# A change to a kernel

A Trainium2 kernel in Tile for eight cores. Each change is traced through the code before it is run; then its result is given, and at the end why.

## The inputs

From the reference program:

~~~python
D_MODEL = 1024
BATCH = 1
SEQ = 4096
DEPTH = 1
N_META = 16
RET_HEADS = 4
RET_WIDTH = D_MODEL // 2
RET_DV = RET_WIDTH // RET_HEADS
RET_DK = RET_DV // 2
RET_QK_WIDTH = RET_HEADS * RET_DK
CHUNK = 128
ROPE_BASE = 10000.0
POOL_WINDOWS = (2, 4, 8, 16)
POOL_GROUPS = len(POOL_WINDOWS)
POOL_WIDTH = D_MODEL // 2
POOL_CH = POOL_WIDTH // POOL_GROUPS
MIX_WIDTH = RET_WIDTH + POOL_WIDTH
IN_COLS = 2 * RET_QK_WIDTH + 2 * RET_WIDTH + POOL_WIDTH
N_GROUPS = 4
EXPERTS_PER_GROUP = 8
N_EXPERTS = N_GROUPS * EXPERTS_PER_GROUP
D_EXPERT = D_MODEL // 2
TOP_K = 2
MOE_BLOCK = 128
LN_EPS = 1e-5
GN_EPS = 1e-6
ALPHA = (2 * DEPTH) ** 0.25
BETA = (8 * DEPTH) ** -0.25
kernel_name = 'hybrid_retention_pool_hmoe'
_drawn_inputs = setup_float32
def setup_float32(seed: int = 0) -> dict:
    key = jax.random.key(0)
    ks = jax.random.split(key, 22)
    def nrm(k, shape, scale):
        return jax.random.normal(k, shape, jnp.float32) * scale
    return {
        'x': nrm(ks[0], (BATCH, SEQ, D_MODEL), 1.0),
        'meta_tokens': nrm(ks[1], (N_META, D_MODEL), 1.0),
        'ln_emb_g': 1.0 + nrm(ks[2], (D_MODEL,), 0.02),
        'ln_emb_b': nrm(ks[3], (D_MODEL,), 0.02),
        'w_in': nrm(ks[4], (DEPTH, D_MODEL, IN_COLS), D_MODEL ** -0.5),
        'pool_w': nrm(ks[5], (DEPTH, POOL_GROUPS, POOL_CH, POOL_CH), POOL_CH ** -0.5),
        'pool_b': nrm(ks[6], (DEPTH, POOL_GROUPS, POOL_CH), 0.01),
        'pool_scale': 1.0 + nrm(ks[7], (DEPTH, POOL_WIDTH), 0.02),
        'w_out': nrm(ks[8], (DEPTH, MIX_WIDTH, D_MODEL), BETA * MIX_WIDTH ** -0.5),
        'ln1_g': 1.0 + nrm(ks[9], (DEPTH, D_MODEL), 0.02),
        'ln1_b': nrm(ks[10], (DEPTH, D_MODEL), 0.02),
        'router_group_w': nrm(ks[11], (DEPTH, D_MODEL, N_GROUPS), D_MODEL ** -0.5),
        'router_group_b': nrm(ks[12], (DEPTH, N_GROUPS), 0.01),
        'router_expert_w': nrm(ks[13], (DEPTH, D_MODEL, N_EXPERTS), D_MODEL ** -0.5),
        'router_expert_b': nrm(ks[14], (DEPTH, N_EXPERTS), 0.01),
        'expert_w_gate': nrm(ks[15], (DEPTH, N_EXPERTS, D_MODEL, D_EXPERT), D_MODEL ** -0.5),
        'expert_w_up': nrm(ks[16], (DEPTH, N_EXPERTS, D_MODEL, D_EXPERT), D_MODEL ** -0.5),
        'expert_w_down': nrm(ks[17], (DEPTH, N_EXPERTS, D_EXPERT, D_MODEL), BETA * D_EXPERT ** -0.5),
        'ln2_g': 1.0 + nrm(ks[18], (DEPTH, D_MODEL), 0.02),
        'ln2_b': nrm(ks[19], (DEPTH, D_MODEL), 0.02),
    }
def setup_float32(seed=0):
    import zlib
    import numpy as np
    out = dict(_drawn_inputs(seed))
    spreads = {}
    factors = {'meta_tokens': 14.487,
     'pool_b': 7.91,
     'pool_scale': 5.467,
     'router_group_b': 19.037,
     'router_expert_b': 19.616,
     'ln2_g': 8.426,
     'ln2_b': 8.266,
     'ln_emb_b': 3.491}
    for name, (base, spread) in spreads.items():
        noise = np.random.default_rng([zlib.crc32(name.encode()), seed]).standard_normal(out[name].shape)
        drawn = base * np.exp(spread * noise) if base else spread * noise
        out[name] = __import__('jax').numpy.asarray(drawn.astype(out[name].dtype))
    for name, factor in factors.items():
        out[name] = (out[name] * factor).astype(out[name].dtype)
    return out
def setup_inputs():
    return {k: jnp.asarray(v).astype(jnp.bfloat16) for k, v in setup_float32(0).items()}
~~~

## The kernel

This version passes the check below. Parts that the changes do not touch are left out, as marked.

~~~python
import contextlib
import numpy as np
import ml_dtypes
import concourse.bass as bass
import concourse.tile as tile
from concourse import mybir
F32 = mybir.dt.float32
BF = mybir.dt.bfloat16
ALU = mybir.AluOpType
AF = mybir.ActivationFunctionType
AX = mybir.AxisListType
G8 = [list(range(8))]
P = 128
D = 1024
T = 4
NE = 32
ALPHA = 2.0 ** 0.25
# ... lines 18 to 20 left out
def _consts():
    c = {}
    h = np.arange(4)
    gam = 1.0 - 2.0 ** (-5.0 - h)
    inv = 10000.0 ** (-np.arange(32, dtype=np.float64) / 32)
    pos = np.arange(4112, dtype=np.float64)
    ang = (pos[:, None] * inv[None, :].astype(np.float32).astype(np.float64))
    cos, sin = np.cos(ang), np.sin(ang)
    cosf = np.concatenate([cos, cos], 1)
    sinf = np.concatenate([-sin, sin], 1)
    i = (pos - 16) % 128
    dq = gam[None, :] ** i[:, None]
    dk = gam[None, :] ** (-i[:, None]) * 0.125
    dec = np.concatenate([dq, dk], 1)
    full = np.stack([cosf[:, None, :] * dec[:, :, None], sinf[:, None, :] * dec[:, :, None]], 1)
    full = full.reshape(4112, 2, 512)
    c["rope"] = full[16:].reshape(4096, 1024).astype(NPBF)
    ext = np.zeros((32, 2, 256))
    ext[:16] = full[:16, :, 256:]
    c["rope_ext"] = ext.reshape(32, 512).astype(NPBF)
    wst = np.zeros((8, 128, 9, 2))
    for core in range(8):
        for half in range(2):
            for pair in range(2):
                g = gam[2 * pair + half]
                for cp in range(core):
                    wst[core, half * 64:half * 64 + 64, cp, pair] = g ** (512.0 * (core - 1 - cp))
                wst[core, half * 64:half * 64 + 64, 8, pair] = g ** (512.0 * core + 128.0)
    g128 = np.zeros((8, 128, 2))
    for half in range(2):
        for pair in range(2):
            g128[:, half * 64:half * 64 + 64, pair] = gam[2 * pair + half] ** 128.0
    em = np.zeros((8, 128, 2))
# ... lines 54 to 60 stand in the diff
            for back in range(w):
                j = ii - back
                v = 1.0 / w - (1.0 if back == 0 else 0.0)
                if j >= 0:
                    band[j, g, 0, ii] = v
                else:
                    band[128 + j, g, 1, ii] = v
                    band[32 + j, g, 2, ii] = v
    c["band"] = band.reshape(128, 4 * 3 * 128).astype(NPBF)
    m = np.zeros((128, 3, 128))
    jj, i2 = np.meshgrid(np.arange(128), np.arange(128), indexing="ij")
    m[:, 0] = (i2 >= jj)
    m[:, 1] = np.eye(128)
    m[:, 2] = (jj < i2)
    c["m128"] = m.reshape(128, 384).astype(NPBF)
    return c
class Ctx:
    pass
def load_consts(k):
    nc, cp = k.nc, k.cpool
    cs = _consts()
    k.dram = {n: nc.inline_tensor(v, name="c_" + n) for n, v in cs.items()}
    pid = k.pid
    k.mhalf = cp.tile([P, 4], F32, name="mhalf")
    nc.vector.memset(k.mhalf[:], -0.5)
    k.m128 = cp.tile([P, 3, 128], BF, name="m128")
    nc.sync.dma_start(out=k.m128[:], in_=k.dram["m128"][:, :].rearrange("p (a b) -> p a b", a=3))
    k.causal, k.ident, k.tri = k.m128[:, 0], k.m128[:, 1], k.m128[:, 2]
# ... lines 89 to 124 stand in the diff
        k.bc[n] = t_
    k.pool_w = k.apool.tile([P, 4, 128], BF, name="pool_w")
    nc.scalar.dma_start(out=k.pool_w[:], in_=k.ins["pool_w"][0].rearrange("g c d -> c g d"))
    k.w_out = k.apool.tile([P, 8, D], BF, name="w_out")
    nc.scalar.dma_start(out=k.w_out[:], in_=k.ins["w_out"][0].rearrange("(k p) c -> p k c", p=128))
    k.rw = cp.tile([P, 8, 36], BF, name="rw")
    nc.scalar.dma_start(out=k.rw[:, :, 0:4], in_=k.ins["router_group_w"][0].rearrange("(k p) c -> p k c", p=128))
    nc.scalar.dma_start(out=k.rw[:, :, 4:36], in_=k.ins["router_expert_w"][0].rearrange("(k p) c -> p k c", p=128))
# ... lines 133 to 138 stand in the diff
    for j in range(width // 512):
        nc.vector.bn_stats(out=st[:n, j], in_=src[j] if isinstance(src, list) else src[:, j * 512:(j + 1) * 512])
    mv = k.small.tile([P, 2], F32, name="mv")
    nc.vector.bn_aggr(out=mv[:n], in_=st[:n].rearrange("p a b -> p (a b)"))
    rs = k.small.tile([P, 2], F32, name="rs")
    nc.gpsimd.tensor_scalar(rs[:n, 0:1], mv[:n, 1:2], eps, None, ALU.add)
    nc.gpsimd.tensor_tensor(rs[:n, 0:1], rs[:n, 0:1], k.mhalf[:n, 0:1], ALU.pow)
    nc.vector.scalar_tensor_tensor(rs[:n, 1:2], mv[:n, 0:1], -1.0, rs[:n, 0:1], ALU.mult, ALU.mult)
    return mv, rs
def embed_tile(k, src, n, hT, off, res):
    nc = k.nc
    mv, rs = ln_stats(k, src, n, 1e-5)
    xn = k.work.tile([P, D], BF, name="xn")
    nc.vector.tensor_scalar(xn[:n], src, mv[:n, 0:1], rs[:n, 0:1], ALU.subtract, ALU.mult)
    pt = k.ptr.tile([P, 8, 128], BF, name="tr")
    for j in range(8):
        nc.tensor.transpose(pt[:, j, :n], xn[:n, j * 128:(j + 1) * 128], k.ident[:n, :n])
    for j in range(8):
        if j % 2:
            nc.vector.tensor_scalar(hT[:, j, off:off + n], pt[:, j, :n], k.cols[:, j:j + 1], k.cols[:, 8 + j:9 + j], ALU.mult, ALU.add)
        else:
            nc.scalar.activation(hT[:, j, off:off + n], pt[:, j, :n], AF.Identity, bias=k.cols[:, 8 + j:9 + j], scale=k.cols[:, j:j + 1])
    if res is not None:
        nc.gpsimd.tensor_tensor(res, xn[:n], k.bc["ln_emb_g"][:n], ALU.mult)
        nc.gpsimd.tensor_tensor(res, res, k.bc["ln_emb_b"][:n], ALU.add)
def proj(k, hT, off, n, a, b):
    nc = k.nc
    ps = k.pmm.tile([P, 512], F32, name="mm")
    for j in range(8):
        nc.tensor.matmul(ps[:n, :b - a], lhsT=hT[:, j, off:off + n], rhs=k.w_in[:, j, a:b], start=(j == 0), stop=(j == 7))
    return ps
def rope(k, ps, n, nh, tab, out):
    nc = k.nc
    w = nh * 64
    a = k.work.tile([P, 512], BF, name="ra")
    b = k.work.tile([P, 512], BF, name="rb_")
    nc.vector.tensor_tensor(a[:n, :w], ps[:n, :w], tab[:, 0, :], ALU.mult)
    pv = ps[:n, :w].rearrange("p (h s d) -> p h s d", s=2, d=32)
    bv = b[:n, :w].rearrange("p (h s d) -> p h s d", s=2, d=32)
    tv = tab[:, 1, :].rearrange("p (h s d) -> p h s d", s=2, d=32)
    for s in range(2):
        nc.vector.tensor_tensor(bv[:, :, s, :], pv[:, :, 1 - s, :], tv[:, :, s, :], ALU.mult)
    nc.gpsimd.tensor_tensor(out, a[:n, :w], b[:n, :w], ALU.add)
def phase_a(k):
    nc = k.nc
    cp = k.cpool
    pt = k.ptr.tile([P, 8, 128], BF, name="tr")
    nc.tensor.transpose(pt[:, 0, :24], k.rows[:, :], k.ident[:24, :24])
    k.cols = k.apool.tile([P, 32], F32, name="cols")
    nc.vector.tensor_copy(k.cols[:, 0:24], pt[:, 0, :24])
    nc.vector.tensor_tensor(k.cols[:, 24:28], k.cols[:, 16:20], k.cols[:, 20:24], ALU.mult)
# ... lines 190 to 204 stand in the diff
    ke = k.apool.tile([32, 256], BF, name="ke")
    rope(k, proj(k, hTe, 0, 32, 256, 512), 32, 4, k.rope_ext, ke[:])
    ve = k.apool.tile([32, 512], BF, name="ve")
    nc.scalar.copy(ve[:], proj(k, hTe, 0, 32, 512, 1024)[:32])
    kvm = k.pmm.tile([P, 512], F32, name="mm")
    for h in range(4):
        o = 64 * (h % 2)
        nc.tensor.matmul(kvm[o:o + 64, (h // 2) * 128:(h // 2) * 128 + 128], lhsT=ke[:16, h * 64:h * 64 + 64], rhs=ve[:16, h * 128:h * 128 + 128], start=True, stop=True)
    kvms = k.apool.tile([P, 2, 128], F32, name="kvms")
    nc.vector.tensor_copy(kvms[:], kvm[:, 0:256].rearrange("p (a b) -> p a b", a=2))
    kvs = []
    for t in range(T):
        qk_t = k.apool.tile([P, 512], BF, name=f"qk{t}")
        rope(k, proj(k, hT, t * 128, P, 0, 512), P, 8, k.rope[:, t], qk_t[:])
        qk.append(qk_t)
        v_t = k.apool.tile([P, 512], BF, name=f"v{t}")
        nc.scalar.copy(v_t[:], proj(k, hT, t * 128, P, 512, 1024)[:])
        v.append(v_t)
        kv = k.pmm.tile([P, 512], F32, name="mm")
        for h in range(4):
            o = 64 * (h % 2)
            nc.tensor.matmul(kv[o:o + 64, (h // 2) * 128:(h // 2) * 128 + 128], lhsT=qk_t[:, 256 + h * 64:320 + h * 64], rhs=v_t[:, h * 128:h * 128 + 128], start=True, stop=True)
        kv_s = k.apool.tile([P, 2, 128], F32, name=f"kv{t}")
        nc.scalar.copy(kv_s[:], kv[:, 0:256].rearrange("p (a b) -> p a b", a=2))
        kvs.append(kv_s)
    loc = k.apool.tile([P, 2, 128], F32, name="loc")
    for t in range(T):
        for pr in range(2):
            g = pc[:, 18 + pr:19 + pr]
            if t == 0:
                nc.gpsimd.tensor_scalar(loc[:, pr], kvs[0][:, pr], g, None, ALU.mult)
# ... lines 236 to 245 stand in the diff
        nc.vector.tensor_scalar(R[:, pr], kvms[:, pr], pc[:, 16 + pr:17 + pr], None, ALU.mult)
        for c in range(8):
            nc.vector.scalar_tensor_tensor(R[:, pr], every[:, c, pr], pc[:, 2 * c + pr:2 * c + pr + 1], R[:, pr], ALU.mult, ALU.add)
    ue = k.apool.tile([32, 512], BF, name="ue")
    nc.scalar.copy(ue[:], proj(k, hTe, 0, 32, 1536, 2048)[:32])
    for t in range(T):
        u_t = k.apool.tile([P, 512], BF, name=f"u{t}")
        nc.scalar.copy(u_t[:], proj(k, hT, t * 128, P, 1536, 2048)[:])
        u.append(u_t)
        s_t = k.apool.tile([P, 512], BF, name=f"sg{t}")
        nc.scalar.activation(s_t[:], proj(k, hT, t * 128, P, 1024, 1536)[:], AF.Silu)
        sg.append(s_t)
    k.qz = []
    for i in range(2):
        qz = k.apool.tile([P, 2, 2, 128], BF, name=f"qz{i}")
        nc.gpsimd.memset(qz[:], 0.0)
        k.qz.append(qz)
    mixT = k.apool.tile([P, 8, 512], BF, name="mixT")
    for t in range(T):
        ts = slice(t * 128, t * 128 + 128)
        pp = k.pmm.tile([P, 512], F32, name="mm")
        for g in range(4):
            cs = slice(g * 128, g * 128 + 128)
            nc.tensor.matmul(pp[:, cs], lhsT=u[t][:, cs], rhs=k.band[:, g, 0], start=True, stop=False)
            if t == 0:
                nc.tensor.matmul(pp[:, cs], lhsT=ue[:, cs], rhs=k.band[:32, g, 2], start=False, stop=True)
            else:
                nc.tensor.matmul(pp[:, cs], lhsT=u[t - 1][96:128, cs], rhs=k.band[96:128, g, 1], start=False, stop=True)
        pT = k.work.tile([P, 512], BF, name="pT")
        nc.scalar.copy(pT[:], pp[:])
        p2 = k.pmm.tile([P, 512], F32, name="mm")
        for g in range(4):
            cs = slice(g * 128, g * 128 + 128)
            nc.tensor.matmul(p2[:, cs], lhsT=k.pool_w[:, g], rhs=pT[:, cs], start=True, stop=True)
        for g in range(4):
            nc.scalar.activation(mixT[:, 4 + g, ts], p2[:, g * 128:g * 128 + 128], AF.Identity, bias=k.cols[:, 24 + g:25 + g], scale=k.cols[:, 20 + g:21 + g])
        pt = k.ptr.tile([P, 8, 128], BF, name="tr")
        for j in range(4):
            nc.tensor.transpose(pt[:, j], qk[t][:, j * 128:j * 128 + 128], k.ident)
        kT = k.work.tile([P, 2, 128], BF, name="kT")
        nc.vector.tensor_copy(kT[:], pt[:, 2:4])
        qz = k.qz[t % 2]
        nc.scalar.copy(qz[0:64, :, 0], pt[0:64, 0:2])
        nc.vector.tensor_copy(qz[64:128, :, 1], pt[64:128, 0:2])
        sc = k.pmm.tile([P, 512], F32, name="mm")
        for pr in range(2):
            nc.tensor.matmul(sc[:, pr * 256:pr * 256 + 256], lhsT=kT[:, pr], rhs=qz[:, pr].rearrange("p a b -> p (a b)"), start=True, stop=True)
        sT = k.work.tile([P, 4, 128], BF, name="sT")
        nc.vector.tensor_tensor(sT[:], sc[:].rearrange("p (h i) -> p h i", h=4), k.causal.unsqueeze(1).broadcast_to([P, 4, 128]), ALU.mult)
        Rb = k.work.tile([P, 2, 128], BF, name="Rb")
        nc.gpsimd.tensor_copy(Rb[:], R[:])
        ro = k.pmm.tile([P, 512], F32, name="mm")
        for h in range(4):
            o = 64 * (h % 2)
            hs = slice(h * 128, h * 128 + 128)
            nc.tensor.matmul(ro[:, hs], lhsT=sT[:, h], rhs=v[t][:, hs], start=True, stop=False)
            nc.tensor.matmul(ro[:, hs], lhsT=qz[:, h // 2, h % 2], rhs=Rb[:, h // 2], start=False, stop=True)
        if t < T - 1:
            for pr in range(2):
                nc.gpsimd.tensor_tensor(R[:, pr], R[:, pr], kvs[t][:, pr], ALU.add)
                nc.gpsimd.tensor_scalar(R[:, pr], R[:, pr], pc[:, 18 + pr:19 + pr], None, ALU.mult)
        st = k.small.tile([P, 4, 6], F32, name="gst")
        mv = k.small.tile([P, 4, 2], F32, name="gmv")
        for h in range(4):
            nc.vector.bn_stats(out=st[:, h], in_=ro[:, h * 128:h * 128 + 128])
            nc.vector.bn_aggr(out=mv[:, h], in_=st[:, h])
        rs = k.small.tile([P, 4], F32, name="grs")
        nc.gpsimd.tensor_scalar(rs[:], mv[:, :, 1], 1e-6, None, ALU.add)
        nc.gpsimd.tensor_tensor(rs[:], rs[:], k.mhalf[:], ALU.pow)
        rn = k.work.tile([P, 512], BF, name="rn")
        for h in range(4):
            hs = slice(h * 128, h * 128 + 128)
            nc.vector.tensor_scalar(rn[:, hs], ro[:, hs], mv[:, h, 0:1], rs[:, h:h + 1], ALU.subtract, ALU.mult)
        nc.vector.tensor_tensor(rn[:], rn[:], sg[t][:], ALU.mult)
        pt = k.ptr.tile([P, 8, 128], BF, name="tr")
# ... lines 321 to 327 stand in the diff
        for j in range(2):
            po = k.pmm.tile([P, 512], F32, name="mm")
# ... lines 330 to 342 stand in the diff
    xn = k.work.tile([P, D], BF, name="xn")
    nc.scalar.activation(xn[:], x1[:], AF.Identity, bias=rs[:, 1:2], scale=rs[:, 0:1])
# ... lines 345 to 471 stand in the diff
~~~

## The check

Each version is built for the chip and then run in the instruction-level simulator with its race detector on. The run must end, and the outputs must be finite and agree with the reference within bounds. A version can fail by a data race, a semaphore race, a deadlock, NaN or inf, wrong values, a read of memory that it has not written, or a refusal by the build. The simulator fills memory that was never written with NaN and refuses most reads of bytes that still belong to an earlier tile. Tile gives a tile its slot at its first write; tiles of one tag take their slots in the order in which the code first writes them, while other ready work may be reordered; a deadlock over slots is found when the kernel is built.

## Change 1, to the kernel above

~~~diff
--- before.py
+++ after.py
@@ -54,7 +54,7 @@
     em[:, :16, 1] = 1.0
     em[0, 16:32, 1] = 1.0
     em[1:, 16:32, 0] = 1.0
-    c["percore"] = np.concatenate([wst.reshape(8, 128, 18), g128, em], 2).reshape(8 * 128, 22).astype(np.float32)
+    c["percore"] = np.concatenate([wst.reshape(8, 128, 18), g128, em, np.broadcast_to(np.arange(8.0)[:, None, None], (8, 128, 1))], 2).reshape(8 * 128, 23).astype(np.float32)
     band = np.zeros((128, 4, 3, 128))
     for g, w in enumerate((2, 4, 8, 16)):
         for ii in range(128):
@@ -89,36 +89,40 @@
     k.xt = []
     x = k.ins["x"]
     for t in range(T):
-        xt = k.apool.tile([P, D], BF, name=f"x{t}")
+        xt = k.big.tile([P, D], BF, name=f"x{t}", offset=(32 + 2 * t) * 1024)
         nc.sync.dma_start(out=xt[:], in_=x[0, bass.ds(pid * 512 + t * 128, 128), :])
         k.xt.append(xt)
-    k.xa = k.apool.tile([32, D], BF, name="xa")
-    k.xb = k.apool.tile([32, D], BF, name="xb")
+    k.xa = k.big.tile([32, D], BF, name="xa", offset=56 * 1024)
+    k.xb = k.big.tile([32, D], BF, name="xb", offset=58 * 1024)
     mt = k.ins["meta_tokens"]
     hb = k.hbase
     for half in range(2):
         nc.sync.dma_start(out=k.xa[16 * half:16 * half + 16], in_=x[0, bass.ds(hb, 16), :])
         nc.scalar.dma_start(out=k.xb[16 * half:16 * half + 16], in_=mt[:, :])
-    k.percore = k.apool.tile([P, 22], F32, name="percore")
+    k.percore = k.cpool.tile([P, 23], F32, name="percore")
     nc.sync.dma_start(out=k.percore[:], in_=k.dram["percore"][bass.ds(pid * 128, 128), :])
+    k.me = k.percore[:, 22:23]
     k.rows = k.apool.tile([24, 128], BF, name="rows")
     nc.scalar.dma_start(out=k.rows[0:8], in_=k.ins["ln_emb_g"][:].rearrange("(k p) -> k p", p=128))
     nc.scalar.dma_start(out=k.rows[8:16], in_=k.ins["ln_emb_b"][:].rearrange("(k p) -> k p", p=128))
     nc.scalar.dma_start(out=k.rows[16:20], in_=k.ins["pool_b"][0])
     nc.scalar.dma_start(out=k.rows[20:24], in_=k.ins["pool_scale"][0].rearrange("(k p) -> k p", p=128))
-    k.w_in = k.apool.tile([P, 8, 2048], BF, name="w_in")
+    k.w_in = k.big.tile([P, 8, 2048], BF, name="w_in", offset=0)
     wi = k.ins["w_in"][0].rearrange("(k p) c -> p k c", p=128)
     for (a, b) in ((256, 512), (512, 1024), (0, 256), (1536, 2048), (1024, 1536)):
         nc.sync.dma_start(out=k.w_in[:, :, a:b], in_=wi[:, :, a:b])
     k.rope_ext = k.apool.tile([32, 2, 256], BF, name="rope_ext")
     nc.scalar.dma_start(out=k.rope_ext[:], in_=k.dram["rope_ext"][:, :].rearrange("p (a b) -> p a b", a=2))
-    k.rope = k.apool.tile([P, T, 2, 512], BF, name="rope")
+    k.rope = k.big.tile([P, T, 2, 512], BF, name="rope", offset=48 * 1024)
     nc.scalar.dma_start(out=k.rope[:], in_=k.dram["rope"][bass.ds(pid * 512, 512), :].rearrange("(t p) (a b) -> p t a b", p=128, a=2))
     k.band = k.apool.tile([P, 4, 3, 128], BF, name="band")
     nc.scalar.dma_start(out=k.band[:], in_=k.dram["band"][:, :].rearrange("p (a b c) -> p a b c", a=4, b=3))
     k.bc = {}
     for n in ("ln_emb_g", "ln_emb_b", "ln1_g", "ln1_b", "ln2_g", "ln2_b"):
-        t_ = cp.tile([P, D], BF, name="bc_" + n)
+        if n.startswith("ln_emb"):
+            t_ = k.big.tile([P, D], BF, name="bc_" + n, offset=(60 if n[-1] == "g" else 62) * 1024)
+        else:
+            t_ = cp.tile([P, D], BF, name="bc_" + n)
         src = k.ins[n]
         src = src[:] if len(src.shape) == 1 else src[0]
         nc.scalar.dma_start(out=t_[:], in_=src.partition_broadcast(128))
@@ -133,6 +137,14 @@
     k.rb = cp.tile([P, 36], BF, name="rb")
     nc.scalar.dma_start(out=k.rb[:, 0:4], in_=k.ins["router_group_b"][0].partition_broadcast(128))
     nc.scalar.dma_start(out=k.rb[:, 4:36], in_=k.ins["router_expert_b"][0].partition_broadcast(128))
+def load_experts(k):
+    nc, pid = k.nc, k.pid
+    k.wg = k.big.tile([P, 32, 512], BF, name="wg", offset=64 * 1024)
+    k.wu = k.big.tile([P, 32, 512], BF, name="wu", offset=32 * 1024)
+    k.wd = k.big.tile([P, 16, 1024], BF, name="wd", offset=0)
+    for t_, n, kk in ((k.wg, "expert_w_gate", 8), (k.wd, "expert_w_down", 4), (k.wu, "expert_w_up", 8)):
+        for g in range(4):
+            nc.sync.dma_start(out=t_[:, g * kk:(g + 1) * kk], in_=k.ins[n][0, bass.ds(pid + 8 * g, 1)].rearrange("e (k p) c -> p (e k) c", p=128))
 def ln_stats(k, src, n, eps, width=D):
     nc = k.nc
     st = k.small.tile([P, width // 512, 6], F32, name="st")
@@ -190,15 +202,15 @@
     for n in ("ln_emb_g", "ln_emb_b"):
         nc.gpsimd.tensor_scalar(k.bc[n][:], k.bc[n][:], ALPHA, None, ALU.mult)
     pc = k.percore
-    xe = k.work.tile([32, D], BF, name="xe")
+    xe = k.xa
     nc.vector.tensor_scalar(k.xb[:], k.xb[:], pc[:32, 21:22], None, ALU.mult)
     nc.vector.scalar_tensor_tensor(xe[:], k.xa[:], pc[:32, 20:21], k.xb[:], ALU.mult, ALU.add)
     hTe = k.apool.tile([P, 8, 32], BF, name="hTe")
     embed_tile(k, xe[:], 32, hTe, 0, None)
-    hT = k.apool.tile([P, 8, 512], BF, name="hT")
+    hT = k.big.tile([P, 8, 512], BF, name="hT", offset=40 * 1024)
     res = []
     for t in range(T):
-        r = k.apool.tile([P, D], BF, name=f"res{t}")
+        r = cp.tile([P, D], BF, name=f"res{t}")
         embed_tile(k, k.xt[t][:], P, hT, t * 128, r[:])
         res.append(r)
     qk, v, u, sg = [], [], [], []
@@ -236,10 +248,12 @@
             else:
                 nc.gpsimd.tensor_tensor(loc[:, pr], loc[:, pr], kvs[t][:, pr], ALU.add)
                 nc.gpsimd.tensor_scalar(loc[:, pr], loc[:, pr], g, None, ALU.mult)
-    every = k.apool.tile([P, 8, 2, 128], F32, name="every_st")
+    every = k.apool.tile([P, 8, 2, 128], BF, name="every_st")
+    locb = k.apool.tile([P, 2, 128], BF, name="locb")
+    nc.gpsimd.tensor_copy(locb[:], loc[:])
     with tc_collective(k, [every[:]]) as cc:
         (s,) = cc.sems
-        inc = cc.remote_dma_broadcast_einops(every[:], loc[:], remote_sem=s, repeat="R p a b -> S p R a b")
+        inc = cc.remote_dma_broadcast_einops(every[:], locb[:], remote_sem=s, repeat="R p a b -> S p R a b")
         cc.wait_inc(s, inc, acquire=[every[:]])
     R = k.apool.tile([P, 2, 128], F32, name="Rst")
     for pr in range(2):
@@ -321,7 +335,8 @@
         for h in range(4):
             nc.tensor.transpose(pt[:, h], rn[:, h * 128:h * 128 + 128], k.ident)
         nc.vector.tensor_copy(mixT[:, 0:4, ts], pt[:, 0:4])
-    k.h1, k.h1T = [], cp.tile([P, 8, 512], BF, name="h1T")
+    k.h1 = []
+    k.lg = k.cpool.tile([P, T, 36], F32, name="lg")
     for t in range(T):
         ts = slice(t * 128, t * 128 + 128)
         x1 = k.work.tile([P, D], F32, name="x1")
@@ -330,13 +345,19 @@
             for kk in range(8):
                 nc.tensor.matmul(po[:], lhsT=mixT[:, kk, ts], rhs=k.w_out[:, kk, j * 512:j * 512 + 512], start=(kk == 0), stop=(kk == 7))
             nc.vector.tensor_tensor(x1[:, j * 512:j * 512 + 512], po[:], res[t][:, j * 512:j * 512 + 512], ALU.add)
-        h1 = cp.tile([P, D], BF, name=f"h1_{t}")
+        h1 = res[t]
         layer_norm(k, x1, h1, "ln1_g", "ln1_b")
         k.h1.append(h1)
         pt = k.ptr.tile([P, 8, 128], BF, name="tr")
         for j in range(8):
             nc.tensor.transpose(pt[:, j], h1[:, j * 128:j * 128 + 128], k.ident)
-        nc.vector.tensor_copy(k.h1T[:, :, ts], pt[:])
+        h1T = k.work.tile([P, 8, 128], BF, name="h1T")
+        nc.vector.tensor_copy(h1T[:], pt[:])
+        ps = k.pmm.tile([P, 512], F32, name="mm")
+        for j in range(8):
+            nc.tensor.matmul(ps[:, :36], lhsT=h1T[:, j], rhs=k.rw[:, j], start=(j == 0), stop=(j == 7))
+        nc.vector.tensor_tensor(k.lg[:, t], ps[:, :36], k.rb[:], ALU.add)
+        k.ag_h1(t)
 def layer_norm(k, x1, out, g, b):
     nc = k.nc
     mv, rs = ln_stats(k, x1, P, 1e-5)
@@ -345,127 +366,350 @@
     nc.vector.tensor_tensor(xn[:], xn[:], k.bc[g][:], ALU.mult)
     nc.gpsimd.tensor_tensor(out[:], xn[:], k.bc[b][:], ALU.add)
 def router(k):
-    nc, cp = k.nc, k.cpool
-    lg = cp.tile([P, T, 36], F32, name="lg")
-    for t in range(T):
-        ps = k.pmm.tile([P, 512], F32, name="mm")
-        for j in range(8):
-            nc.tensor.matmul(ps[:, :36], lhsT=k.h1T[:, j, t * 128:t * 128 + 128], rhs=k.rw[:, j], start=(j == 0), stop=(j == 7))
-        nc.vector.tensor_tensor(lg[:, t], ps[:, :36], k.rb[:], ALU.add)
-    g = cp.tile([P, T, 8], F32, name="g8")
+    nc, mp = k.nc, k.mpool
+    lg = k.lg
+    g = mp.tile([P, T, 8], F32, name="g8")
     nc.vector.memset(g[:], -3.0e38)
     nc.vector.tensor_copy(g[:, :, 0:4], lg[:, :, 0:4])
-    gm = cp.tile([P, T, 8], F32, name="gm")
-    gi = cp.tile([P, T, 8], mybir.dt.uint32, name="gi")
+    gm = mp.tile([P, T, 8], F32, name="gm")
+    gi = mp.tile([P, T, 8], mybir.dt.uint32, name="gi")
     for t in range(T):
         nc.vector.max_with_indices(gm[:, t], gi[:, t], g[:, t])
-    k.gif = cp.tile([P, T], F32, name="gif")
+    k.gif = mp.tile([P, T], F32, name="gif")
     nc.vector.tensor_copy(k.gif[:], gi[:, :, 0])
-    d = cp.tile([P, T, 4], F32, name="gd")
+    d = mp.tile([P, T, 4], F32, name="gd")
     nc.vector.tensor_tensor(d[:], lg[:, :, 0:4], gm[:, :, 0:1].broadcast_to([P, T, 4]), ALU.subtract)
-    th = cp.tile([P, T, 4], F32, name="gth")
+    th = mp.tile([P, T, 4], F32, name="gth")
     nc.scalar.activation(th[:], d[:], AF.Tanh, scale=0.5)
-    den = cp.tile([P, T, 4], F32, name="gden")
+    den = mp.tile([P, T, 4], F32, name="gden")
     nc.vector.tensor_scalar(den[:], th[:], -1.0, 1.0, ALU.mult, ALU.add)
     nc.vector.reciprocal(den[:], den[:])
     nc.vector.scalar_tensor_tensor(th[:], th[:], 1.0, den[:], ALU.add, ALU.mult)
-    gs = cp.tile([P, T], F32, name="gs")
+    gs = mp.tile([P, T], F32, name="gs")
     nc.vector.tensor_reduce(gs[:], th[:], AX.X, ALU.add)
-    gp = cp.tile([P, T], F32, name="gp")
+    gp = mp.tile([P, T], F32, name="gp")
     nc.vector.reciprocal(gp[:], gs[:])
-    sel = cp.tile([P, T, 8], F32, name="sel")
+    sel = mp.tile([P, T, 8], F32, name="sel")
     nc.vector.memset(sel[:], 0.0)
-    oh = cp.tile([P, T, 4], F32, name="goh")
-    tmp = cp.tile([P, T, 8], F32, name="seltmp")
+    oh = mp.tile([P, T, 4], F32, name="goh")
+    tmp = mp.tile([P, T, 8], F32, name="seltmp")
     for gg in range(4):
         nc.vector.tensor_scalar(oh[:, :, gg], k.gif[:], float(gg), None, ALU.is_equal)
         nc.vector.tensor_tensor(tmp[:], lg[:, :, 4 + 8 * gg:12 + 8 * gg], oh[:, :, gg:gg + 1].broadcast_to([P, T, 8]), ALU.mult)
         nc.vector.tensor_tensor(sel[:], sel[:], tmp[:], ALU.add)
-    em = cp.tile([P, T, 8], F32, name="em")
-    ei = cp.tile([P, T, 8], mybir.dt.uint32, name="ei")
+    em = mp.tile([P, T, 8], F32, name="em")
+    ei = mp.tile([P, T, 8], mybir.dt.uint32, name="ei")
     for t in range(T):
         nc.vector.max_with_indices(em[:, t], ei[:, t], sel[:, t])
-    k.eif = cp.tile([P, T, 2], F32, name="eif")
+    k.eif = mp.tile([P, T, 2], F32, name="eif")
     nc.vector.tensor_copy(k.eif[:], ei[:, :, 0:2])
-    dd = cp.tile([P, T], F32, name="edd")
+    dd = mp.tile([P, T], F32, name="edd")
     nc.vector.tensor_tensor(dd[:], em[:, :, 0], em[:, :, 1], ALU.subtract)
-    t2 = cp.tile([P, T], F32, name="et2")
+    t2 = mp.tile([P, T], F32, name="et2")
     nc.scalar.activation(t2[:], dd[:], AF.Tanh, scale=0.5)
-    k.w12 = cp.tile([P, T, 2], F32, name="w12")
+    k.w12 = mp.tile([P, T, 2], F32, name="w12")
     nc.vector.tensor_scalar(k.w12[:, :, 0], t2[:], 0.5, 0.5, ALU.mult, ALU.add)
     nc.vector.tensor_scalar(k.w12[:, :, 1], t2[:], -0.5, 0.5, ALU.mult, ALU.add)
     nc.vector.tensor_tensor(k.w12[:], k.w12[:], gp[:].unsqueeze(2).broadcast_to([P, T, 2]), ALU.mult)
 def tc_collective(k, outs):
     return k.tc.collective(replica_groups=G8, shared_outs=outs, sems=1)
-def moe_dense(k):
-    nc, cp = k.nc, k.cpool
-    wd_ = cp.tile([P, T, 32], F32, name="wdense")
-    e1 = cp.tile([P, T, 2], F32, name="eabs")
-    nc.vector.scalar_tensor_tensor(e1[:], k.gif[:].unsqueeze(2).broadcast_to([P, T, 2]), 8.0, k.eif[:], ALU.mult, ALU.add)
-    it = cp.tile([P, 32], F32, name="iota32")
-    nc.gpsimd.iota(it[:], pattern=[[1, 32]], base=0, channel_multiplier=0, allow_small_or_imprecise_dtypes=True)
-    for t in range(T):
-        tmp = k.small.tile([P, 32], F32, name="wdt")
-        nc.vector.tensor_scalar(tmp[:], it[:], e1[:, t, 0:1], k.w12[:, t, 0:1], ALU.is_equal, ALU.mult)
-        nc.vector.tensor_scalar(wd_[:, t], it[:], e1[:, t, 1:2], k.w12[:, t, 1:2], ALU.is_equal, ALU.mult)
-        nc.vector.tensor_tensor(wd_[:, t], wd_[:, t], tmp[:], ALU.add)
-    acc = []
-    for t in range(T):
-        a = k.wpool.tile([P, D], F32, name=f"acc{t}", bufs=1)
-        nc.vector.tensor_scalar(a[:], k.h1[t][:], ALPHA, None, ALU.mult)
-        acc.append(a)
-    for e in range(NE):
-        wg = k.wpool.tile([P, 8, 512], BF, name="wg")
-        wu = k.wpool.tile([P, 8, 512], BF, name="wu")
-        wd = k.wpool.tile([P, 4, 1024], BF, name="wd")
-        nc.sync.dma_start(out=wg[:], in_=k.ins["expert_w_gate"][0, e].rearrange("(k p) c -> p k c", p=128))
-        nc.sync.dma_start(out=wu[:], in_=k.ins["expert_w_up"][0, e].rearrange("(k p) c -> p k c", p=128))
-        nc.sync.dma_start(out=wd[:], in_=k.ins["expert_w_down"][0, e].rearrange("(k p) c -> p k c", p=128))
-        aT = k.work.tile([P, 4, 512], BF, name="aT")
-        for c in range(4):
-            pg = k.pmm.tile([P, 512], F32, name="mm")
-            for j in range(8):
-                nc.tensor.matmul(pg[:], lhsT=wg[:, j, c * 128:c * 128 + 128], rhs=k.h1T[:, j], start=(j == 0), stop=(j == 7))
-            pu = k.pmm.tile([P, 512], F32, name="mm")
-            for j in range(8):
-                nc.tensor.matmul(pu[:], lhsT=wu[:, j, c * 128:c * 128 + 128], rhs=k.h1T[:, j], start=(j == 0), stop=(j == 7))
-            sgt = k.work.tile([P, 512], BF, name="sgt")
-            nc.scalar.activation(sgt[:], pg[:], AF.Silu)
-            nc.vector.tensor_tensor(aT[:, c], sgt[:], pu[:], ALU.mult)
-        for t in range(T):
+CAP = 208
+NR = 3
+NB = 12
+I32 = mybir.dt.int32
+def route(k):
+    nc, cp, mp = k.nc, k.cpool, k.mpool
+    pay = mp.tile([P, T, 4], BF, name="pay")
+    nc.vector.memset(pay[:], 0.0)
+    nc.vector.tensor_copy(pay[:, :, 0], k.gif[:])
+    nc.vector.tensor_copy(pay[:, :, 1:3], k.eif[:])
+    pt = k.ptr.tile([P, 8, 128], BF, name="tr")
+    nc.tensor.transpose(pt[:16, 0], pay[:].rearrange("p a b -> p (a b)"), k.ident)
+    payT = mp.tile([16, 128], BF, name="payT")
+    nc.vector.tensor_copy(payT[:], pt[:16, 0])
+    every = mp.tile([16, 8, 128], BF, name="every_r")
+    with tc_collective(k, [every[:]]) as cc:
+        (s,) = cc.sems
+        inc = cc.remote_dma_broadcast_einops(every[:], payT[:], remote_sem=s, repeat="R p f -> S p R f")
+        cc.wait_inc(s, inc, acquire=[every[:]])
+    def iota(name, pattern, base=0, cm=0):
+        n = 1
+        for _, c in pattern:
+            n *= c
+        t_ = mp.tile([P, n], F32, name=name)
+        nc.gpsimd.iota(t_[:], pattern=pattern, base=base, channel_multiplier=cm, allow_small_or_imprecise_dtypes=True)
+        return t_
+    k.i128 = iota("i128", [[1, 128]])
+    k.i128b = mp.tile([P, 128], BF, name="i128b")
+    nc.gpsimd.tensor_copy(k.i128b[:], k.i128[:])
+    i8 = k.i128[:, 0:8]
+    own_base = iota("own_base", [[CAP, 8], [0, 4]])
+    tile_i = iota("tile_i", [[1, 32]])
+    part_i = iota("part_i", [[0, 32]], cm=1)
+    ones = mp.tile([P, 128], BF, name="ones")
+    nc.gpsimd.memset(ones[:], 1.0)
+    onesf = mp.tile([P, 128], F32, name="onesf")
+    nc.gpsimd.memset(onesf[:], 1.0)
+    O = mp.tile([P, 2, T, 8], BF, name="O")
+    for j in range(2):
+        nc.vector.tensor_tensor(O[:, j], k.eif[:, :, j:j + 1].broadcast_to([P, T, 8]), i8.unsqueeze(1).broadcast_to([P, T, 8]), ALU.is_equal)
+    Os = mp.tile([P, T, 8], BF, name="Os")
+    nc.vector.tensor_tensor(Os[:], O[:, 0], O[:, 1], ALU.add)
+    ps = k.pmm.tile([P, 512], F32, name="mm")
+    nc.tensor.matmul(ps[:, 0:32], lhsT=k.tri, rhs=Os[:].rearrange("p a b -> p (a b)"), start=True, stop=True)
+    nc.tensor.matmul(ps[:, 32:64], lhsT=ones[:], rhs=Os[:].rearrange("p a b -> p (a b)"), start=True, stop=True)
+    rk = mp.tile([P, T, 8], F32, name="rk")
+    pre = mp.tile([P, T, 8], F32, name="rkpre")
+    tot = mp.tile([P, T, 8], F32, name="rktot")
+    nc.vector.tensor_copy(tot[:], ps[:, 32:64].rearrange("p (a b) -> p a b", a=T))
+    nc.vector.memset(pre[:, 0], 0.0)
+    for t in range(1, T):
+        nc.vector.tensor_tensor(pre[:, t], pre[:, t - 1], tot[:, t - 1], ALU.add)
+    nc.vector.tensor_tensor(rk[:], ps[:, 0:32].rearrange("p (a b) -> p a b", a=T), pre[:], ALU.add)
+    recv = mp.tile([P, 2, T], F32, name="recv")
+    tm = mp.tile([P, T, 8], F32, name="rtm")
+    rd = mp.tile([P, 2, T], F32, name="rrd")
+    for j in range(2):
+        nc.vector.tensor_tensor(tm[:], O[:, j], rk[:], ALU.mult)
+        nc.vector.tensor_reduce(recv[:, j], tm[:], AX.X, ALU.add)
+    nc.vector.tensor_scalar(rd[:], recv[:], float(CAP), 7.0 * CAP, ALU.is_ge, ALU.mult)
+    tm2 = mp.tile([P, 2, T], F32, name="rtm2")
+    nc.vector.tensor_scalar(tm2[:], recv[:], 2.0 * CAP, 7.0 * CAP, ALU.is_ge, ALU.mult)
+    nc.vector.tensor_tensor(recv[:], recv[:], rd[:], ALU.add)
+    nc.vector.tensor_tensor(recv[:], recv[:], tm2[:], ALU.add)
+    for j in range(2):
+        nc.vector.scalar_tensor_tensor(recv[:, j], k.eif[:, :, j], float(CAP), recv[:, j], ALU.mult, ALU.add)
+    k.recv_i = mp.tile([P, 2, T], I32, name="recv_i")
+    nc.vector.tensor_copy(k.recv_i[:], recv[:])
+    pt = k.ptr.tile([P, 8, 128], BF, name="tr")
+    for c in range(8):
+        nc.tensor.transpose(pt[:, c, 0:16], every[:, c], k.ident[:16, :16])
+    rt = mp.tile([P, 8, 16], F32, name="rt")
+    nc.vector.tensor_copy(rt[:], pt[:, :, 0:16])
+    rv = rt[:].rearrange("p c (t v) -> p (c t) v", v=4)
+    gv, i1, i2 = rv[:, :, 0], rv[:, :, 1], rv[:, :, 2]
+    me = k.me[:, 0:1]
+    A = mp.tile([P, 32], F32, name="A")
+    nc.vector.tensor_scalar(A[:], i1, me, None, ALU.is_equal)
+    nc.vector.scalar_tensor_tensor(A[:], i2, me, A[:], ALU.is_equal, ALU.add)
+    MA = mp.tile([P, 5, 32], BF, name="MA")
+    for g in range(4):
+        nc.vector.scalar_tensor_tensor(MA[:, g], gv, float(g), A[:], ALU.is_equal, ALU.mult)
+    nc.vector.tensor_copy(MA[:, 4], A[:])
+    ps = k.pmm.tile([P, 512], F32, name="mm")
+    MAf = MA[:].rearrange("p a b -> p (a b)")
+    nc.tensor.matmul(ps[:, 0:160], lhsT=k.tri, rhs=MAf, start=True, stop=True)
+    nc.tensor.matmul(ps[:, 256:416], lhsT=ones[:], rhs=MAf, start=True, stop=True)
+    tot = mp.tile([P, 5, 32], F32, name="tot")
+    nc.vector.tensor_copy(tot[:], ps[:, 256:416].rearrange("p (a b) -> p a b", a=5))
+    sinc = mp.tile([P, 4, 32], F32, name="sinc")
+    nc.vector.tensor_tensor_scan(sinc[:].rearrange("p a b -> p (a b)"), onesf[:], tot[:, 0:4].rearrange("p a b -> p (a b)"), 0.0, ALU.mult, ALU.add)
+    n4 = mp.tile([P, 4], F32, name="n4")
+    nc.vector.tensor_reduce(n4[:], tot[:, 0:4], AX.X, ALU.add)
+    ni = mp.tile([P, 4], I32, name="ni")
+    nc.vector.tensor_scalar(ni[:], n4[:], 127.0, None, ALU.add)
+    nc.vector.tensor_scalar(ni[:], ni[:], 7, None, ALU.arith_shift_right)
+    nb = mp.tile([P, 4], F32, name="nb")
+    nc.vector.tensor_copy(nb[:], ni[:])
+    nbc = mp.tile([P, 4], F32, name="nbc")
+    nc.vector.tensor_tensor_scan(nbc[:], onesf[:, 0:4], nb[:], 0.0, ALU.mult, ALU.add)
+    adj = mp.tile([P, 4], F32, name="adj")
+    nc.vector.tensor_tensor(adj[:], nbc[:], nb[:], ALU.subtract)
+    nc.vector.tensor_scalar(adj[:], adj[:], 128.0, None, ALU.mult)
+    nc.vector.tensor_tensor(adj[:], adj[:], n4[:], ALU.add)
+    nc.vector.tensor_tensor(adj[:], adj[:], sinc[:, :, 31], ALU.subtract)
+    sl = mp.tile([P, 4, 32], F32, name="sl")
+    nc.vector.tensor_tensor(sl[:], sinc[:], tot[:, 0:4], ALU.subtract)
+    nc.vector.tensor_tensor(sl[:], sl[:], ps[:, 0:128].rearrange("p (a b) -> p a b", a=4), ALU.add)
+    nc.vector.tensor_tensor(sl[:], sl[:], adj[:].unsqueeze(2).broadcast_to([P, 4, 32]), ALU.add)
+    nc.vector.tensor_tensor(sl[:], sl[:], MA[:, 0:4], ALU.mult)
+    slot = mp.tile([P, 32], F32, name="slot")
+    nc.vector.tensor_reduce(slot[:], sl[:].rearrange("p a b -> p b a"), AX.X, ALU.add)
+    nc.vector.scalar_tensor_tensor(slot[:], A[:], -1.0, slot[:], ALU.add, ALU.add)
+    sli = mp.tile([P, 32], I32, name="sli")
+    nc.vector.tensor_copy(sli[:], slot[:])
+    hi_i = mp.tile([P, 2, 32], I32, name="hi_i")
+    nc.vector.tensor_scalar(hi_i[:, 0], sli[:], 7, None, ALU.arith_shift_right)
+    nc.vector.tensor_scalar(hi_i[:, 1], sli[:], 127, None, ALU.bitwise_and)
+    k.hl = mp.tile([P, 2, 32], BF, name="hl")
+    nc.vector.tensor_copy(k.hl[:], hi_i[:])
+    ta = tot[:, 4].rearrange("p (o t) -> p o t", t=4)
+    pa = mp.tile([P, 8, 4], F32, name="pa")
+    nc.gpsimd.memset(pa[:, :, 0:1], 0.0)
+    for t in range(1, 4):
+        nc.gpsimd.tensor_tensor(pa[:, :, t], pa[:, :, t - 1], ta[:, :, t - 1], ALU.add)
+    rr = mp.tile([P, 32], F32, name="rr")
+    nc.vector.tensor_tensor(rr[:], ps[:, 128:160], pa[:].rearrange("p o t -> p (o t)"), ALU.add)
+    r1 = mp.tile([P, 32], F32, name="rr1")
+    r2 = mp.tile([P, 32], F32, name="rr2")
+    nc.gpsimd.tensor_scalar(r1[:], rr[:], float(CAP), 7.0 * CAP, ALU.is_ge, ALU.mult)
+    nc.gpsimd.tensor_scalar(r2[:], rr[:], 2.0 * CAP, 7.0 * CAP, ALU.is_ge, ALU.mult)
+    nc.gpsimd.tensor_tensor(rr[:], rr[:], r1[:], ALU.add)
+    nc.gpsimd.tensor_tensor(rr[:], rr[:], r2[:], ALU.add)
+    nc.gpsimd.tensor_tensor(rr[:], rr[:], own_base[:], ALU.add)
+    rri = mp.tile([P, 32], I32, name="rri")
+    nc.gpsimd.tensor_scalar(rri[:], rr[:], 1.0, None, ALU.add)
+    rhl = mp.tile([P, 2, 32], I32, name="rhl")
+    nc.vector.tensor_scalar(rhl[:, 0], rri[:], 5, None, ALU.arith_shift_right)
+    nc.vector.tensor_scalar(rhl[:, 1], rri[:], 31, None, ALU.bitwise_and)
+    k.V = mp.tile([P, 4, 32], BF, name="V")
+    nc.gpsimd.tensor_copy(k.V[:, 0], part_i[:])
+    nc.gpsimd.tensor_copy(k.V[:, 1], tile_i[:])
+    nc.gpsimd.tensor_copy(k.V[:, 2:4], rhl[:])
+    k.lo = mp.tile([P, 32, 128], BF, name="oh_lo")
+    for q in range(4):
+        qs = slice(q * 8, q * 8 + 8)
+        nc.vector.tensor_tensor(k.lo[:, qs], k.hl[:, 1, qs].unsqueeze(2).broadcast_to([P, 8, 128]), k.i128b[:].unsqueeze(1).broadcast_to([P, 8, 128]), ALU.is_equal)
+    eg = mp.tile([P, 36], F32, name="eg")
+    nc.vector.tensor_scalar(eg[:], k.i128[:, 0:36], nbc[:, 0:1], None, ALU.is_ge)
+    for g in (1, 2):
+        nc.vector.scalar_tensor_tensor(eg[:], k.i128[:, 0:36], nbc[:, g:g + 1], eg[:], ALU.is_ge, ALU.add)
+    k.egi = mp.tile([P, 40], I32, name="egi")
+    nc.vector.tensor_copy(k.egi[:, 0:36], eg[:])
+    nc.vector.tensor_copy(k.egi[:, 36:37], nbc[:, 3:4])
+    oa = mp.tile([P, 8, 32], BF, name="oa")
+    ob = mp.tile([P, 8, 32], BF, name="ob")
+    nc.vector.tensor_tensor(oa[:], i1.unsqueeze(1).broadcast_to([P, 8, 32]), i8.unsqueeze(2).broadcast_to([P, 8, 32]), ALU.is_equal)
+    nc.vector.tensor_tensor(ob[:], i2.unsqueeze(1).broadcast_to([P, 8, 32]), i8.unsqueeze(2).broadcast_to([P, 8, 32]), ALU.is_equal)
+    nc.gpsimd.tensor_tensor(oa[:], oa[:], ob[:], ALU.add)
+    pc_ = k.pmm.tile([P, 512], F32, name="mm")
+    nc.tensor.matmul(pc_[:, 0:256], lhsT=ones[:], rhs=oa[:].rearrange("p a b -> p (a b)"), start=True, stop=True)
+    cnt = mp.tile([P, 64], F32, name="cnt")
+    nc.vector.tensor_reduce(cnt[:], pc_[:, 0:256].rearrange("p (a b) -> p a b", b=4), AX.X, ALU.add)
+    mx = mp.tile([P, 1], F32, name="mxc")
+    nc.vector.tensor_reduce(mx[:], cnt[:], AX.X, ALU.max)
+    nc.vector.tensor_copy(k.egi[:, 37:38], mx[:])
+def lists(k, b0):
+    nc, mp = k.nc, k.mpool
+    oh = mp.tile([P, 32, NB], BF, name="oh_hi")
+    nc.vector.tensor_tensor(oh[:], k.hl[:, 0].unsqueeze(2).broadcast_to([P, 32, NB]), k.i128b[:, b0:b0 + NB].unsqueeze(1).broadcast_to([P, 32, NB]), ALU.is_equal)
+    rhs = mp.tile([P, 4, 32, NB], BF, name="rhs_l")
+    for v in range(4):
+        nc.vector.tensor_tensor(rhs[:, v], oh[:], k.V[:, v].unsqueeze(2).broadcast_to([P, 32, NB]), ALU.mult)
+    ps = k.pmm.tile([P, 512], F32, name="mm")
+    psv = ps[:, 0:4 * NB].rearrange("p (v b) -> p v b", v=4)
+    for i in range(32):
+        nc.tensor.matmul(psv, lhsT=k.lo[:, i], rhs=rhs[:, :, i], start=(i == 0), stop=(i == 31))
+    L = mp.tile([P, 4, NB], F32, name="L")
+    nc.vector.tensor_copy(L[:], psv)
+    tok = mp.tile([P, NB], I32, name="tok")
+    ret = mp.tile([P, NB], I32, name="ret")
+    nc.vector.scalar_tensor_tensor(tok[:], L[:, 1], 128.0, L[:, 0], ALU.mult, ALU.add)
+    nc.vector.tensor_scalar(L[:, 3], L[:, 3], -1.0, None, ALU.add)
+    nc.vector.scalar_tensor_tensor(ret[:], L[:, 2], 32.0, L[:, 3], ALU.mult, ALU.add)
+    return tok, ret
+def blocks(k, b0):
+    nc, wk = k.nc, k.mwork
+    tok, ret = lists(k, b0)
+    for b in range(NB):
+        eg = nc.values_load(k.egi[0:1, b0 + b:b0 + b + 1], engines=(mybir.EngineType.PE,), min_val=0, max_val=3, skip_runtime_bounds_check_because="computed below 4")
+        xg = wk.tile([P, D], BF, name="xg", bufs=3)
+        nc.gpsimd.indirect_dma_start(out=xg[:], out_offset=None, in_=k.h1all[:, :], in_offset=bass.IndirectOffsetOnAxis(ap=tok[:, b:b + 1], axis=0))
+        pt = k.ptr.tile([P, 8, 128], BF, name="tr")
+        for j in range(8):
+            nc.tensor.transpose(pt[:, j], xg[:, j * 128:j * 128 + 128], k.ident)
+        xT = wk.tile([P, 8, 128], BF, name="xT")
+        nc.vector.tensor_copy(xT[:], pt[:])
+        pg = k.pmm.tile([P, 512], F32, name="mm")
+        for j in range(8):
+            nc.tensor.matmul(pg[:], lhsT=xT[:, j], rhs=k.wg[:, bass.ds(eg * 8 + j, 1)], start=(j == 0), stop=(j == 7))
+        pu = k.pmm.tile([P, 512], F32, name="mm")
+        for j in range(8):
+            nc.tensor.matmul(pu[:], lhsT=xT[:, j], rhs=k.wu[:, bass.ds(eg * 8 + j, 1)], start=(j == 0), stop=(j == 7))
+        sl = wk.tile([P, 512], BF, name="silu")
+        nc.scalar.activation(sl[:], pg[:], AF.Silu)
+        a = wk.tile([P, 512], BF, name="act")
+        nc.vector.tensor_tensor(a[:], sl[:], pu[:], ALU.mult)
+        pt = k.ptr.tile([P, 8, 128], BF, name="tr")
+        for j in range(4):
+            nc.tensor.transpose(pt[:, j], a[:, j * 128:j * 128 + 128], k.ident)
+        aT = wk.tile([P, 4, 128], BF, name="aT")
+        nc.vector.tensor_copy(aT[:], pt[:, 0:4])
+        y = wk.tile([P, D], BF, name="y", bufs=3)
+        for h in range(2):
+            py = k.pmm.tile([P, 512], F32, name="mm")
+            for j in range(4):
+                nc.tensor.matmul(py[:], lhsT=aT[:, j], rhs=k.wd[:, bass.ds(eg * 4 + j, 1), h * 512:h * 512 + 512], start=(j == 0), stop=(j == 3))
+            (nc.scalar.copy if h else nc.vector.tensor_copy)(y[:, h * 512:h * 512 + 512], py[:])
+        nc.gpsimd.indirect_dma_start(out=k.sendb[:, :], out_offset=bass.IndirectOffsetOnAxis(ap=ret[:, b:b + 1], axis=0), in_=y[:], in_offset=None, oob_is_err=False)
+def moe(k):
+    nc, tc = k.nc, k.tc
+    route(k)
+    blocks(k, 0)
+    regs = nc.values_load(k.egi[0:1, 36:37], min_val=0, max_val=36, skip_runtime_bounds_check_because="computed below 37")
+    with tc.If(regs > NB):
+        blocks(k, NB)
+    with tc.If(regs > 2 * NB):
+        blocks(k, 2 * NB)
+    mxr = nc.values_load(k.egi[0:1, 37:38], min_val=0, max_val=512, skip_runtime_bounds_check_because="computed below 513")
+    def a2a(r):
+        rows = slice(r * 8 * CAP, (r + 1) * 8 * CAP)
+        with tc_collective(k, [k.recvb[rows, :]]) as cc:
+            (s,) = cc.sems
+            inc = cc.remote_dma_broadcast_einops(k.recvb[rows, :].flatten(), k.sendb[rows, :].flatten(), remote_sem=s, rearrange="R (S c) -> S (R c)")
+            cc.wait_inc(s, inc, acquire=[k.recvb[rows, :]])
+    a2a(0)
+    for r in (1, 2):
+        with tc.If(mxr > r * CAP):
+            a2a(r)
+def combine(k, out_tile):
+    nc, wk = k.nc, k.mwork
+    for t in range(T):
+        ys = []
+        for j in range(2):
+            yg = wk.tile([P, D], BF, name=f"yg{j}")
+            nc.gpsimd.indirect_dma_start(out=yg[:], out_offset=None, in_=k.recvb[:, :], in_offset=bass.IndirectOffsetOnAxis(ap=k.recv_i[:, j, t:t + 1], axis=0))
+            ys.append(yg)
+        dg = wk.tile([P, 3, 128], BF, name="dg")
+        for j in range(2):
+            nc.vector.tensor_scalar(dg[:, j], k.ident, k.w12[:, t, j:j + 1], None, ALU.mult)
+        x2 = wk.tile([P, D], F32, name="x2")
+        for h in range(2):
+            hs = slice(h * 512, h * 512 + 512)
+            po = k.pmm.tile([P, 512], F32, name="mm")
             for j in range(2):
-                py = k.pmm.tile([P, 512], F32, name="mm")
-                for c in range(4):
-                    nc.tensor.matmul(py[:], lhsT=aT[:, c, t * 128:t * 128 + 128], rhs=wd[:, c, j * 512:j * 512 + 512], start=(c == 0), stop=(c == 3))
-                js = slice(j * 512, j * 512 + 512)
-                nc.vector.scalar_tensor_tensor(acc[t][:, js], py[:], wd_[:, t, e:e + 1], acc[t][:, js], ALU.mult, ALU.add)
-    return acc
+                nc.tensor.matmul(po[:], lhsT=dg[:, j], rhs=ys[j][:, hs], start=(j == 0), stop=(j == 1))
+            nc.vector.scalar_tensor_tensor(x2[:, hs], k.h1[t][:, hs], ALPHA, po[:], ALU.mult, ALU.add)
+        layer_norm(k, x2, out_tile[:, t], "ln2_g", "ln2_b")
 def kernel(tc, ins, outs):
     nc = tc.nc
     k = Ctx()
     k.nc, k.tc, k.ins = nc, tc, ins
     k.pid = nc.partition_id()
     k.hbase = nc.s_assert_within((k.pid * 512 + 4080) % 4096, 0, 4080)
+    k.h1all = nc.dram_tensor("h1all", [4096, D], BF)
+    k.sendb = nc.dram_tensor("sendb", [NR * 8 * CAP, D], BF)
+    k.recvb = nc.dram_tensor("recvb", [NR * 8 * CAP, D], BF)
+    def ag_h1(t):
+        dst = k.h1all[:, :].rearrange("(r t p) d -> t p r d", t=T, p=P)[t]
+        with tc_collective(k, [dst]) as cc:
+            (s,) = cc.sems
+            inc = cc.remote_dma_broadcast_einops(dst, k.h1[t][:], remote_sem=s, repeat="R p d -> S p R d", exact_deps=True)
+            cc.wait_inc(s, inc, acquire=[dst])
+    k.ag_h1 = ag_h1
     with (
         tc.sbuf_pool(name="const", bufs=1) as k.cpool,
-        tc.sbuf_pool(name="work", bufs=2) as k.work,
+        tc.sbuf_pool(name="big", bufs=1) as k.big,
         tc.sbuf_pool(name="small", bufs=4) as k.small,
         tc.psum_pool(name="pmm", bufs=6) as k.pmm,
         tc.psum_pool(name="ptr", bufs=2) as k.ptr,
-        contextlib.ExitStack() as k.stack,
     ):
-        with tc.sbuf_pool(name="apool", bufs=1) as k.apool:
+        with tc.sbuf_pool(name="work", bufs=2) as k.work, tc.sbuf_pool(name="apool", bufs=1) as k.apool:
             load_consts(k)
             phase_a(k)
-        router(k)
-        k.wpool = k.stack.enter_context(tc.sbuf_pool(name="wpool", bufs=2))
-        acc = moe_dense(k)
-        o = k.wpool.tile([P, T, D], BF, name="o", bufs=1)
-        for t in range(T):
-            layer_norm(k, acc[t], o[:, t], "ln2_g", "ln2_b")
-        every = nc.dram_tensor("every", [4096, D], BF)
-        with tc_collective(k, [every[:, :]]) as cc:
-            (s,) = cc.sems
-            inc = cc.remote_dma_broadcast_einops(every[:, :].rearrange("(r t p) d -> p r t d", p=128, t=4), o[:], remote_sem=s, repeat="R p t d -> S p R t d")
-            cc.wait_inc(s, inc, acquire=[every[:, :]])
-        nc.sync.dma_start(out=outs[0][0], in_=every[:, :])
+        with (
+            tc.sbuf_pool(name="mpool", bufs=1, reuse_waits="tile") as k.mpool,
+            tc.sbuf_pool(name="mwork", bufs=2, reuse_waits="tile") as k.mwork,
+        ):
+            k.work = k.mwork
+            load_experts(k)
+            router(k)
+            moe(k)
+            o = k.mpool.tile([P, T, D], BF, name="o")
+            combine(k, o)
+            every = nc.dram_tensor("every", [4096, D], BF)
+            with tc_collective(k, [every[:, :]]) as cc:
+                (s,) = cc.sems
+                inc = cc.remote_dma_broadcast_einops(every[:, :].rearrange("(r t p) d -> p r t d", p=128, t=4), o[:], remote_sem=s, repeat="R p t d -> S p R t d")
+                cc.wait_inc(s, inc, acquire=[every[:, :]])
+            nc.sync.dma_start(out=outs[0][0], in_=every[:, :])
~~~

### Trace

1. The hunks in order.
 - percore grows to 23 columns, with the core number in column 22.
 - x, xa, xb, w_in, rope and ln_emb rows move to pool big at fixed offsets; percore moves to cpool; k.me is new.
 - load_experts adds wg, wu and wd in big.
 - xe aliases xa; hT moves to big; res moves to cpool.
 - every_st becomes BF, fed by locb.
 - h1 aliases res[t]; h1T becomes a work tile; router logits and ag_h1 move into the loop.
 - router uses mpool.
 - route, lists, blocks, moe and combine replace moe_dense.
 - kernel adds h1all, sendb and recvb in DRAM and new pools.

2. Offsets in big, in KiB. w_in 8*2048*2 B: 0-32. x: 32-40. hT 8*512*2 B: 40-48. rope 4*2*512*2 B: 48-56. xa 56-58, xb 58-60, the ln_emb rows 60-64. None of these overlap. wg takes 64-96, wu 32-64, wd 0-32, each 32 KiB. Only wu and wd cover earlier tiles, whose last readers (the Silu projections, rope, embed_tile) are all in phase_a, before `load_experts(k)`. Tile tracks those accesses; how `offset=` is implemented is not printed, but nothing reads the old names later.

3. Space in phase A, in bytes, small tiles padded to 32.
 - cpool: 32+768+96+8192+576+96+8192+576 = 18528.
 - big: 98304. small: 288*4 = 1152.
 - work: xn 2048, ra 1024, rb_ 1024, pT 1024, kT 512, sT 1024, Rb 512, rn 1024, x1 4096, h1T 2048 = 14336, twice 28672.
 - apool: rows 256, pool_w 1024, w_out 16384, rope_ext 1024, band 3072, cols 128, hTe 512, ke 512, ve 1024, kvms 1024, qk 4096, v 4096, kv 4096, loc 1024, every_st 4096, locb 512, R 1024, ue 1024, u 4096, sg 4096, qz 2048, mixT 8192 = 63360.
 Sum 210016. The Trainium skill's SBUF page gives about 208 KiB usable, so it fits by about 2,800. In the later phase mwork is about 44 KiB and mpool about 32 KiB, far below.

4. Aliases. `scalar_tensor_tensor(xe[:], k.xa[:], ...)` is in place with identical addresses, so each element is read before its own write. In h1 = res[t], both adds into x1 read res[t] before layer_norm writes it, and x1 feeds the norm; the tracked write-after-read orders it. Column 22 comes after 18+2+2 = 22 columns, so k.me is the core number.

5. Ranks on the owner. `tri` is jj < i2, so lhsT=tri counts earlier partitions; pre adds earlier tiles. A rank in [208,416) adds 7*208, giving row 8*208 + e*208 + (rank-208). Past 416 a second 7*208 is added. The largest count is 512 < 624, so three rounds suffice.

6. Ranks on the expert core. pa sums tiles within each owner, own_base gives owner*208, and the same round terms apply. Owner tile t is column c*4+t on both sides, so order agrees. `R (S c) -> S (R c)` sends sender e's owner slice to rows e*208 onward on that owner: this is the address recv holds. Experts `pid + 8 * g` match group-major numbering.

7. Slots. For group 0, adj = 0. For group 1, adj is 128*nb0 minus n0, so tokens begin at block nb0. For an absent token A = 0, slot = -1, hi = -1, lo = 127; hi matches no column of i128b. Blocks number at most 32+3 = 35, within three calls of 12. eg counts nbc of groups 0-2, so lies in 0..3. BF carries at most 4992/32 = 156, partition 127 and tile 31, all exact.

8. Does an empty slot spoil anything? L is 0, so tok = 0, a valid row of h1all, and ret = 0 - 1 = -1 with `oob_is_err=False`. A dropped write is harmless. Even if -1 meant row 4991, that is the last place of round 2, rank 623, which no token reaches. Real rows are unique, so the DMA page's warning on repeated indices does not touch data that is used.

9. Is sendb read where unwritten? `a2a(0)` copies all 1664 rows, while a core writes about 1024. The rest are fill, and they travel into recvb as bytes. combine gathers only recv_i rows, each written by exactly one expert slot, so no NaN enters the matmul with dg. Whether the check objects to the bulk copy itself is not shown; this remains the riskiest access.

10. PSUM and engines. In route, ps columns 0:160 and 256:416 are separate complete groups, the second opened after the first has stopped, in one bank; by the PSUM page first_mm clears bits, not data, so the first result survives. pg and pu each fill one 2 KiB bank. Pools use 6+2 = 8 banks. The GpSimd operations read or write tot, rr, V, oa: SBUF only. The reads of ps are on Vector. Transposes into pt keep BF.

11. Conditionals. mx comes from every_r, which all cores hold alike, so `If(mxr > r * CAP)` is decided alike on eight cores and the collective inside has all its peers. `If(regs > NB)` differs per core but contains only local work, then a2a follows on every core. Mean pair count is 128 against 208, so round 0 is the usual case.

12. Ordering. Gathers read h1all after four `cc.wait_inc(..., acquire=[dst])`; the dst slices partition its 4096 rows. Scatter to sendb and a2a are tracked on the DRAM tensor. every_r is in mpool, which sits where work and the start of apool were; it is declared in shared_outs of its collective, as each remote destination is. For slots, xg and y have 3, pmm 6, and each tile is consumed before its tag needs another round.

13. Values. The state broadcast in BF and the BF gates in dg add roundings at the level already present; the softmax weights and logits stay F32. i128 spans 36 for eg and 12-wide windows up to 36.

14. Weighing: no certain fault was met. The riskiest new access is the bulk read of part-written sendb, closed for the outputs by recv_i naming only written rows. Remaining doubt concerns that read, the thin space margin and offset reuse in big. The forecast is a pass.

Verdict before the run: it passes the check (chance of passing: 66 in 100).

### Result

The version produced NaN or inf.

~~~text
concourse.bass_interp.WorkerFailure: Worker process crashed during simulation: 2 (exit code 1), 6 (exit code 1)
Worker 2 raised bass_rust.NonfiniteError: sendb has 92160 nan elements, 43.269230769230774%
(The other workers' errors are in this exception's `raised`, and on stderr.)
~~~

## Trying a fix

Step 9 met this read. Worker 2's 43.269230769230774% makes 92160 elements part of 212992 = 208*1024, one peer's slice: 90 of its CAP rows were never scattered. All three rounds of `a2a` need initialised `sendb` rows, so all 4992 are zeroed before `moe(k)`.

~~~diff
--- before.py
+++ after.py
@@ -704,4 +704,8 @@
             k.work = k.mwork
             load_experts(k)
+            zero = k.mpool.tile([P, D], BF, name="zero")
+            nc.vector.memset(zero[:], 0.0)
+            for i in range(NR * 8 * CAP // P):
+                nc.sync.dma_start(out=k.sendb[i * P:(i + 1) * P, :], in_=zero[:])
             router(k)
             moe(k)
~~~

The loop runs 39 times and 39*128 = 4992, so every row of all rounds holds zero before the tracked scatters overwrite the used ones. The tile costs 2048 bytes in mpool, whose phase has more than 10 KiB spare. New risk: extra write-after-write waits on `sendb`, and a hidden complaint when combine gathers from `recvb`, whose later rounds may stay unwritten. The gather names only delivered rows, so a pass is likely. Chance of passing: 77 in 100.

The patched version passed the check.

The run confirms that with `sendb` zeroed the kernel passes; the patched version was not run on a chip. It ends the read of unwritten rows. The outputs depend on the same scattered rows as before, so the zeroing only quiets the check. It gives up some freedom of order: the scatters wait for the zero writes, and rounds 1 and 2 are zeroed even where they are not sent. "one peer's slice" is too narrow: the broadcast also sends to the core itself, and the receiver is not printed.

## Why change 1 failed

The deciding rule is the check's own: memory never written is filled with NaN, and most reads of it fail, this send's among them. The source of the send, `k.sendb[rows, :].flatten()`, is such a read, whichever rows `combine` gathers later. Before the change, the dense kernel had no `sendb`.

On a chip the unwritten rows would carry old bytes to rows that nobody gathers, so only the checker objects.

The trace in hindsight. Step 9 stood at the fault and let it go. It wrote "Whether the check objects to the bulk copy itself is not shown", which the check's own statement settles. It proved that the outputs are safe, which is a narrower question than the check's "a read of memory that it has not written". Step 14 repeated the substitution by calling the read "closed for the outputs".

Step 8 is sound about used values, but it also shows that empty slots fill no gap: whether a write at -1 is dropped or lands on row 4991, it reaches none of the rows 0 to 1663 that `a2a(0)` sends. The patched version fills those rows first and leaves the ranks and slots of steps 5 to 7 as they were; its pass agrees with them.

To carry over. When a change sends a fixed-capacity buffer that a data-dependent scatter fills, compare the rows written with the rows the send reads; that the consumer never gathers the gaps does not satisfy a checker that inspects the send's source.
